# A change to a kernel

A Trainium2 kernel in Tile. Each change is traced through the code before it is run; then its result is given, and at the end why.

## The inputs

From the reference program:

~~~python
D_MODEL = 1024
BATCH = 1
SEQ = 128
DEPTH = 2
DEC_BATCH = 1
DEC_SEQ = 256
PAST_LEN = 128
GRID_W = 64
D_MIX = 1024
EPS = 1e-6
ROPE_THETA = 10000.0
NEG_INF = -1e30
N_MOD = 9
D_FF = 2816
QBLOCK = 128
H_A = 4
KV_A = 2
G_A = H_A // KV_A
HD_A = 64
WINDOW_A = 128
BLOCK_A = 128
H_B = 4
DK_B = 64
DV_B = 64
CHUNK_B = 16
H_C = 4
Q_LORA_C = 256
KV_LORA_C = 128
NOPE_C = 64
ROPE_C = 32
V_C = 64
POOL_WINDOWS = (2, 4, 8, 16)
POOL_GROUPS = 4
POOL_CH = 64
SPLIT_SIZES = (H_A * HD_A, KV_A * HD_A, KV_A * HD_A,
               H_B * DK_B, H_B * DV_B, H_B * DK_B, H_B * DK_B, H_B * DV_B,
               Q_LORA_C, KV_LORA_C, ROPE_C,
               POOL_GROUPS * POOL_CH)
SPLIT_POINTS = tuple(int(s) for s in np.cumsum(SPLIT_SIZES)[:-1])
D_IN = int(sum(SPLIT_SIZES))
kernel_name = "hybrid_prefix_diffusion_trunk_step"
~~~

The reference program's inputs, by name, type and shape:

~~~text
x_prompt: float32 [1, 128, 1024]
x_sample: float32 [1, 256, 1024]
c: float32 [1, 1024]
c_ctx: float32 [1024]
cache_attn_k: float32 [1, 2, 2, 128, 64]
cache_attn_v: float32 [1, 2, 2, 128, 64]
state_hgrn: float32 [1, 2, 2, 4, 64, 64]
cache_mla_ckv: float32 [1, 2, 128, 128]
cache_mla_krope: float32 [1, 2, 128, 32]
w_ada: float32 [2, 1024, 9216]
b_ada: float32 [2, 9216]
norm_sub: float32 [2, 3, 1024]
w_ffn_gate: float32 [2, 2, 1024, 2816]
w_ffn_up: float32 [2, 2, 1024, 2816]
w_ffn_down: float32 [2, 2, 2816, 1024]
w_in: float32 [2, 1024, 2464]
w_out: float32 [2, 1024, 1024]
attn_sink: float32 [2, 4]
hgrn_lb_logits: float32 [2, 2, 256]
hgrn_out_norm: float32 [2, 64]
mla_q_norm: float32 [2, 256]
mla_kv_norm: float32 [2, 128]
mla_w_uq: float32 [2, 256, 384]
mla_w_ukv: float32 [2, 128, 512]
pool_w: float32 [2, 4, 64, 64]
pool_scale: float32 [2, 256]
final_norm: float32 [1024]
~~~

## The kernel

This version passes the check below. Parts that the changes do not touch are left out, as marked.

~~~python
import numpy as np
import concourse.bass as bass
import concourse.tile as tile
from concourse import mybir
from concourse._compat import with_exitstack
F32 = mybir.dt.float32
F32R = mybir.dt.float32r
U8 = mybir.dt.uint8
AF = mybir.ActivationFunctionType
ALU = mybir.AluOpType
AX = mybir.AxisListType
PSUM = bass.MemoryType.PSUM
P = 128
D = 1024
KD = D // P
TP, TS = 128, 256
T = TP + TS
NL = 2
# ... lines 19 to 22 left out
OUT_PARTS = ((0, 1, 6, 7), (4, 5, 2, 3))
LOGEXP = "natural_log_exp_and_others"
O1, O2 = 8, 8 + TP + 8
PADT = O2 + TS + 8
@with_exitstack
def trunk(ctx, tc, a):
    nc = tc.nc
    V, S, G, PE = nc.vector, nc.scalar, nc.gpsimd, nc.tensor
    const = ctx.enter_context(tc.tile_pool(name="const", bufs=1))
    sb = ctx.enter_context(tc.tile_pool(name="sb", bufs=1))
    ps = ctx.enter_context(tc.tile_pool(name="ps", bufs=1, space=PSUM))
    cnt = [0]
    def nm(s):
        cnt[0] += 1
        return f"{s}_{cnt[0]}"
    def dbank(s):
        return ps.tile([P, 512], F32, tag="d", name=nm(s), bufs=2)
    def bank(s):
        return ps.tile([P, 512], F32, tag="b", name=nm(s), bufs=2)
    def hbank(s):
# ... lines 43 to 49 stand in the diff
            n = int(np.prod(sh))
            v = t[:, o:o + n]
            if len(sh) == 2:
                v = v.rearrange("p (a b) -> p a b", a=sh[0])
            elif len(sh) == 3:
                v = v.rearrange("p (a b c) -> p a b c", a=sh[0], b=sh[1])
            out.append(v)
            o += n
        assert o <= 2 * T, (s, o)
        return out if len(out) > 1 else out[0]
    def one(s, dt=F32):
        return sb.tile([P, T], dt, tag="one", name=nm(s), bufs=5)
    def tiny(grp, s, n):
        return sb.tile([P, 8], F32, tag="tiny" + grp, name=nm(s), bufs=8)[:, :n]
    def cload(name, shape):
# ... lines 65 to 70 stand in the diff
    S.activation(cpad[:, :, 0:2], cT, AF.Silu)
    ones = const.tile([P, P], F32, tag="ones", name="ones")
    V.memset(ones, 1.0)
    epsb = const.tile([P, 1], F32, tag="epsb", name="epsb")
    V.memset(epsb, EPS)
    mods = [const.tile([P, 72, 2], F32, tag=f"mod{l}", name=f"mod{l}") for l in range(NL)]
    def load_w(src, s):
        t = sb.tile([P, 1024], F32, tag="raw", name=nm("raw" + s), bufs=6)
        n = src.shape[-1]
        nc.sync.dma_start(out=t[:, :n], in_=src)
        return t[:, :n]
    def ada(l, n):
        acc = bank("ada")
        for k in range(KD):
            t = load_w(a["w_ada"][l, k * P:(k + 1) * P, n * D:(n + 1) * D], "ada")
            for g in range(4):
                PE.matmul(acc[32 * g:32 * g + 32, :256], cpad[:, k, :], t[:, g * 256:(g + 1) * 256],
                          start=(k == 0), stop=(k == KD - 1))
            yield
        row = sb.tile([P, 256], F32, tag="adarow", name=nm("adarow"), bufs=1)
        V.tensor_copy(row, acc[:, :256])
        tr = bank("adat")
        for j in range(2):
            PE.transpose(tr[:, j * P:(j + 1) * P], row[:, j * P:(j + 1) * P], ident)
        V.tensor_tensor(
            mods[l][:, n * 8:(n + 1) * 8, :].rearrange("p (g j) t -> p j g t", g=4),
            tr[:, :256].rearrange("p (j g t) -> p j g t", j=2, g=4)[:, :, :, 0:2],
            bada[:, l, n * 8:(n + 1) * 8].rearrange("p (g j) -> p j g", g=4).unsqueeze(3).to_broadcast([P, 2, 4, 2]),
            op=ALU.add)
    def coef(l, s):
        m = mods[l]
        at = const.tile([P, KD, 2], F32, tag=f"A{l}{s}", name=f"A{l}{s}")
        V.scalar_tensor_tensor(
            at, m[:, (3 * s + 1) * 8:(3 * s + 2) * 8, :], 1.0,
            norms[:, l, s, :].unsqueeze(2).to_broadcast([P, KD, 2]), op0=ALU.add, op1=ALU.mult)
        return at, m[:, 3 * s * 8:(3 * s + 1) * 8, :]
    def gate(l, s):
# ... lines 108 to 116 stand in the diff
        lo = sb.tile([P, 1024], F32R, tag="lo", name=nm("lo" + s), bufs=3)[:, :n]
        S.activation(hi, raw, AF.Copy)
        V.tensor_tensor(lo, raw, hi, op=ALU.subtract)
        return hi, lo
    def weights(src, s):
        return split_w(load_w(src, s), s)
    def mm3(out, w, o, x, first, last):
        wh, wl = w[0][:, o:o + P], w[1][:, o:o + P]
        PE.matmul(out, wh, x[0], start=first, stop=False)
        PE.matmul(out, wh, x[1], start=False, stop=False)
        PE.matmul(out, wl, x[0], start=False, stop=last)
    def split_act(src, hi, lo):
        S.activation(hi, src, AF.Copy)
        V.tensor_tensor(lo, src, hi, op=ALU.subtract)
    def rstd_of(dst, acc, n):
        S.activation(dst, acc, AF.Ln, bias=epsb, scale=1.0 / n)
        S.activation(dst, dst, AF.Exp, scale=-0.5)
        return dst
    class Sumsq:
        def __init__(self):
            self.n = 0
        def add(self, k):
            if self.n == 0:
                self.acc = one("ssq")
                S.activation(self.acc, x[k], AF.Square)
            else:
# ... lines 143 to 181 stand in the diff
            act = []
            for fi in range(HF):
# ... lines 184 to 213 stand in the diff
                for z, n in ((0, 6), (1, 5)):
                    src = a["w_dn"][l, i, half, j]
                    w = weights(src[:, :6 * P] if z == 0 else src[:, 6 * P:], "dn")
                    for o in range(n):
                        mm3(b[:, :T], w, o * P, act[fi], fi == 0, fi == HF - 1)
# ... lines 219 to 225 stand in the diff
        while any(k not in done for k in keys):
            yield None
    def run(streams):
        live = [[t0, i, g] for i, (t0, g) in enumerate(streams)]
        while live:
            live.sort(key=lambda e: e[:2])
# ... lines 232 to 234 left out
            except StopIteration:
                live.pop(0)
                continue
            if d is None:
                later = [o[0] for o in live if o is not e]
                assert later, "streams wait for each other"
# ... lines 241 to 247 stand in the diff
            sc = xbank("sc")
            for u in range(2):
                PE.matmul(sc[:, u, :nk], q_of(u, blk), k_of(u, blk), start=True, stop=True)
            if sink is not None and blk > 0:
# ... lines 252 to 269 stand in the diff
            V.reciprocal(sm, sm)
# ... lines 271 to 277 stand in the diff
                    PE.transpose(tr[:, i * P:(i + 1) * P], p[:, u, i * P:(i + 1) * P], ident)
                S.activation(pt[:, u, :nk], tr[:, :nk], AF.Copy)
            bo = bank("po")
            for u in range(2):
                for i, kt in enumerate(kts):
                    PE.matmul(bo[64 * u:64 * u + 64, :P], v_of(u, kt), pt[:, u, i * P:(i + 1) * P],
# ... lines 284 to 290 stand in the diff
        def put(name, v):
# ... lines 292 to 299 stand in the diff
        lw = sb.tile([P, 1792], F32, tag="lw", name=nm("lw"), bufs=1)
        nc.sync.dma_start(out=lw, in_=a["lw"][l])
        wuq = lw[:, :1024].rearrange("p (c h n) -> p c h n", c=2, h=4)
        wuk = lw[:, 1024:1280].rearrange("p (h n) -> p h n", h=4)
# ... lines 304 to 335 stand in the diff
                for jj in range(4):
                    for z in range(2):
                        j = 2 * jj + z
                        w = weights(a["w_out"][l, ph, jj, :, z * 512:(z + 1) * 512], "out")
                        b = dbank("out")
                        for n, k in enumerate(ks):
                            yield from wait(("mix", k))
# ... lines 343 to 411 stand in the diff
            return v[:, :, 0, :], v[:, :, 1, :]
        def flat(t):
            return t.rearrange("p a b -> p (a b)")
        A, B = slice(P, 2 * P), slice(2 * P, 3 * P)
        Pt, St = slice(0, P), slice(P, T)
        def hgrn(c):
            yield from wait("F")
# ... lines 419 to 431 left out
            yield from wait(("bq", c))
            scs = slot("H", "scs", (2, 3, P))
            def scores(lev, qe, ke):
                b2 = hbank("lev")
                for t3 in range(3):
                    ts = slice(t3 * P, (t3 + 1) * P)
# ... lines 438 to 450 left out
            for lev in range(7):
                m = 1 << lev
                nb = T // (2 * m)
                pl, pr = halves(flat(pp), m)
# ... lines 455 to 464 left out
                (ql, qr), (qel, qer), (kel, ker) = halves(q, m), halves(qe, m), halves(ke, m)
                (efl, efr), (ebl, ebr) = halves(e[:, 0, :], m), halves(e[:, 1, :], m)
                (kfl, _), (_, kbr) = halves(kk[:, 0, :], m), halves(kk[:, 1, :], m)
                V.tensor_tensor(qer, qr, efr, op=ALU.mult)
                V.tensor_tensor(qel, ql, ebl, op=ALU.mult)
                if lev == 0:
# ... lines 471 to 478 stand in the diff
                    (pfl, pfr), (sbl, sbr) = halves(pp[:, 0, :], 1), halves(ss[:, 1, :], 1)
                    (sfl, _), (_, pbr) = halves(ss[:, 0, :], 1), halves(pp[:, 1, :], 1)
                    n0, n1 = (nt[:, d, :].unsqueeze(2) for d in range(2))
                    V.tensor_copy(sfl, pfr)
                    V.tensor_copy(pbr, sbl)
                    V.tensor_tensor(n0, pfl, pfr, op=ALU.add)
                    V.tensor_tensor(n1, sbl, sbr, op=ALU.add)
                    V.tensor_copy(pfr, n0)
# ... lines 487 to 493 stand in the diff
            tl = tot[6]
            e = slot("H", "e", (2, T))
            S.activation(e[:, :, B], pp[:, :, B], AF.Exp)
            S.activation(e[:, :, A], ss[:, :, A], AF.Exp)
            S.activation(e[:, 0, Pt], ss[:, 0, Pt], AF.Exp)
            S.activation(e[:, 1, Pt], pp[:, 1, Pt], AF.Exp)
# ... lines 500 to 522 left out
            yield from wait("vn")
            vn = res["vn"]
# ... lines 525 to 535 left out
            so = slot("H", "so", (2, T))
            sq, r = so[:, 0, :], so[:, 1, :]
            S.activation(sq, bo[:, :T], AF.Square)
            g = gb[c][:, 0, :]
            V.tensor_tensor(g, bo[:, :T], g, op=ALU.mult)
            yield 3.0
# ... lines 542 to 548 stand in the diff
            for d in range(2):
                PE.transpose(bt[:, d * P:(d + 1) * P], kfin[:, d, :], ident)
            V.tensor_copy(flat(kft), bt[:, :256])
            bs = bank("st")
            for d in range(2):
                for u in range(2):
# ... lines 555 to 560 left out
        def mla():
            kx, ky = slice(64, 96), slice(96, 128)
            yield from wait("ckv")
            t, ckv = res["ckv"]
# ... lines 565 to 567 left out
            rstd_of(t[:, 1, :], bm[:, :T], P)
            V.scalar_tensor_tensor(ckv[:, :T], t[:, 0, :], kvnorm[:, l:l + 1], t[:, 1, :], op0=ALU.mult, op1=ALU.mult)
            G.dma_start(out=a["o_ckv"][l], in_=ckv[:, :TP])
            yield 3.0
            yield from wait("kr")
            kr = res["kr"]
            def keys(c):
                out = []
                for u in range(2):
                    kc = slot("M", "kc", (512,))
                    V.tensor_copy(kc[kx, :], kr[kx, :])
                    b = bank("kn")
                    PE.matmul(b[:64, :], wuk[:, 2 * c + u, :], ckv, start=True, stop=True)
                    S.activation(kc[:64, :], b[:64, :], AF.Copy)
                    out.append(kc)
                vc = slot("M", "vc", (4, P))
                b = bank("vc")
                for kt in range(4):
                    PE.matmul(b[:, kt * P:(kt + 1) * P], ckv[:, kt * P:(kt + 1) * P], wuv[:, c * P:(c + 1) * P],
                              start=True, stop=True)
                S.activation(flat(vc), b, AF.Copy)
                return out, vc
            kv = keys(0)
            yield 4.0
            yield from wait("cq")
            cq = res["cq"]
# ... lines 594 to 603 left out
            for c in range(2):
                if c == 1:
                    kv = keys(1)
                    yield 3.0
                kc, vc = kv
                qc = slot("M", "qc", (2, T))
                for u in range(2):
                    b = bank("uq")
                    for cc in range(2):
# ... lines 613 to 620 stand in the diff
                yield from attend("M", lambda u, blk: qc[:96, u, blk * P:(blk + 1) * P],
                                  lambda u, blk: kc[u][:96, 0:P] if blk == 0 else kc[u][:96, P:],
                                  lambda u, kt: vc[:, kt, u * 64:(u + 1) * 64],
                                  96 ** -0.5, lambda blk: qc[:, 0, blk * P:(blk + 1) * P])
                finish(4 + c, qc[:, 0, :])
# ... lines 626 to 632 stand in the diff
        def attention():
            for c in range(2):
                yield from wait(("aq", c))
                rope(qa[:, c, :])
                yield 1.5
            yield from wait("ak")
# ... lines 639 to 641 left out
            yield from wait("av")
            bt = bank("vt")
            for i in range(3):
                PE.transpose(bt[:, i * P:(i + 1) * P], res["av"][:, i * P:(i + 1) * P], ident)
            S.activation(va[:, 0:3, :].rearrange("p i v -> p (i v)"), bt[:, :T], AF.Copy)
            G.dma_start(out=a["o_v"][l], in_=va[:, 0, :])
            yield 1.0
            for c in range(2):
                yield from attend("A", lambda u, blk: qa[64 * u:64 * u + 64, c, blk * P:(blk + 1) * P],
                                  lambda u, blk: ka[64 * u:64 * u + 64, 0:P] if blk == 0 else ka[64 * u:64 * u + 64, P:],
                                  lambda u, kt: va[:, kt, 64 * u:64 * u + 64],
                                  0.125, lambda blk: qa[:, c, blk * P:(blk + 1) * P],
                                  sink=(l, slice(2 * c, 2 * c + 2)))
                finish(c, qa[:, c, :])
        def pool(c):
            yield from wait(("dh", c))
            dh, d2, d3 = res["dh", c], slot("M", "d2", (PADT,)), slot("M", "d3", (PADT,))
            def win(dst, src, w, s):
                n0, n1 = w, PADT - w
                G.tensor_tensor(dst[:, n0:n1], src[:, n0 - s[0]:n1 - s[0]], src[:, n0 + s[1]:n1 + s[1]], op=ALU.add)
            def mean(t, u):
                us, ns = slice(64 * u, 64 * u + 64), slice(O1, O2 + TS)
                G.tensor_tensor(d2[us, ns], t[us, ns], invc[us, c, ns], op=ALU.mult)
                G.tensor_tensor(d2[us, ns], d2[us, ns], dh[us, ns], op=ALU.subtract)
            win(d2, dh, 1, (1, 0))
            win(d3, d2, 2, (1, 1))
            if c == 1:
                win(d2, d3, 4, (2, 2))
                win(d3, d2, 8, (4, 4))
            mean(d2, 0)
            mean(d3, 1)
            yield 8.0
            b = bank("pl")
            for o, n, r in ((O1, TP, 0), (O2, TS, TP)):
                PE.matmul(b[:, r:r + n], wpl[:, c, :], d2[:, o:o + n], start=True, stop=True)
            S.activation(dh[:, :T], b[:, :T], AF.Copy, scale=pscale[:, l, c:c + 1])
            finish(6 + c, dh[:, :T])
            yield 1.0
# ... lines 680 to 705 stand in the diff
            later[name] = cload(name, shape)
        bm = const.tile([P, 8, P], U8, tag="bmask", name="bmask")
        for i in range(2):
            t = slot("M", "bmf", (4, P))
            nc.sync.dma_start(out=t, in_=a["bmask"][:, 4 * i:4 * i + 4, :])
            V.tensor_copy(bm[:, 4 * i:4 * i + 4, :], t)
        later["bmask"] = bm
    def lower_bounds():
        lbl = later["lb_logits"]
        def small(s):
            return const.tile([P, NL, 4], F32, tag=s, name=s)
        lbe, lb, lbc, ns = (small(s) for s in ("lbe", "lb", "lbc", "nsink"))
        lbm = const.tile([P, 4], F32, tag="lbm", name="lbm")
        V.tensor_tensor(lbm, lbl[:, 0, :], lbl[:, 1, :], op=ALU.max)
        V.tensor_tensor(lbe, lbl, lbm.unsqueeze(1).to_broadcast([P, NL, 4]), op=ALU.subtract)
# ... lines 721 to 723 left out
        V.tensor_tensor(lbe, lbe, lbm.unsqueeze(1).to_broadcast([P, NL, 4]), op=ALU.mult)
        V.tensor_tensor(lb[:, 0, :], lbe[:, 0, :], lbe[:, 0, :], op=ALU.subtract)
        V.tensor_tensor(lb[:, 1, :], lbe[:, 0, :], lbe[:, 1, :], op=ALU.add)
        V.tensor_tensor(lb[:, 1, :], lb[:, 1, :], lbe[:, 0, :], op=ALU.subtract)
        V.tensor_scalar(lbc, lb, -1.0, 1.0, op0=ALU.mult, op1=ALU.add)
# ... lines 729 to 771 stand in the diff
        V.scalar_tensor_tensor(y, x[k], fnorm[:, k:k + 1], rstd, op0=ALU.mult, op1=ALU.mult)
        nc.sync.dma_start(out=a["o_y"][:, k, :], in_=y)
_OUTS = {
    "o_y": (P, KD, T), "o_k": (NL, P, TP), "o_v": (NL, TP, P), "o_hgrn": (NL, 2, P, 2, 64),
    "o_ckv": (NL, P, TP), "o_kr": (NL, 32, TP),
# ... lines 777 to 779 left out
def _tables():
    f32 = np.float32
    def angles(dim):
        n = dim // 4
        inv = f32(10000.0) ** (-np.arange(n, dtype=f32) / f32(n))
        t = np.arange(TS)
        return np.concatenate([(t // 64).astype(f32)[:, None] * inv, (t % 64).astype(f32)[:, None] * inv], axis=1)
    c = {}
    ang = angles(64).T
# ... lines 789 to 798 stand in the diff
    c["blockones"] = (i[:, None] // 64 == i[None, :] // 64)
    c["amask"] = np.stack([np.where(i[None, :] <= i[:, None], 0, NEG), np.where(i[None, :] >= i[:, None], 0, NEG)], 1)
    inv = np.zeros((P, 2, PADT))
    for g, w in enumerate((2, 4, 8, 16)):
        for o, n in ((O1, TP), (O2, TS)):
# ... lines 804 to 808 left out
    xr = i[:, None] ^ i[None, :]
# ... lines 810 to 812 left out
def _layout(x_prompt, x_sample, c, c_ctx, cache_attn_k, cache_attn_v, state_hgrn, cache_mla_ckv, cache_mla_krope,
# ... lines 814 to 825 left out
    d["w_dn"] = dn.transpose(0, 1, 2, 5, 4, 3, 6).reshape(NL, 2, 2, KD, P, HF * P)
    sp = dict(zip(("aq", "ak", "av", "bq", "bi", "ff", "fb", "bg", "cq", "ckv", "ckr", "dh"),
                  np.split(w_in, np.cumsum([256, 128, 128, 256, 256, 256, 256, 256, 256, 128, 32])[:11], axis=2)))
    aq = sp["aq"].reshape(NL, D, 4, 64)[:, :, [0, 2, 1, 3]].reshape(NL, D, 256)
    kr = np.concatenate([sp["ckv"][..., 64:], sp["ckr"], _swap_cols(sp["ckr"], 16)], axis=2)
# ... lines 831 to 839 stand in the diff
    d["w_out"] = np.stack([wo[:, :, :, :, list(ks)] for ks in OUT_PARTS], axis=1).reshape(NL, 2, 4, P, 1024)
    d["sink"] = np.broadcast_to(attn_sink[:, [0, 2, 1, 3]], (P, NL, 4))
    d["lb_logits"] = hgrn_lb_logits.reshape(NL, 2, 2, P).transpose(3, 0, 1, 2).reshape(P, NL, 4)
    d["hgrn_norm"] = np.concatenate([hgrn_out_norm, hgrn_out_norm], axis=1).T
    d["q_norm"] = mla_q_norm.reshape(NL, 2, P).transpose(2, 0, 1)
# ... lines 845 to 864 left out
def kernel(**inputs):
# ... lines 866 to 884 left out
    ckv = r["o_ckv"].transpose(0, 2, 1)[None]
    kr = r["o_kr"].transpose(0, 2, 1)[None]
    out = (y[None, :TP], y[None, TP:], k, v, st, ckv, kr)
    return tuple(np.ascontiguousarray(o) for o in out)
~~~

## The check

Each version is built for the chip and then run in the instruction-level simulator with its race detector on. The run must end, and the outputs must be finite and agree with the reference within bounds. A version can fail by a data race, a semaphore race, a deadlock, NaN or inf, wrong values, a read of memory that it has not written, or a refusal by the build. The simulator fills memory that was never written with NaN and refuses most reads of bytes that still belong to an earlier tile. Tile gives a tile its slot at its first write; tiles of one tag take their slots in the order in which the code first writes them, while other ready work may be reordered; a deadlock over slots is found when the kernel is built. The race detector takes semaphore waits and drains, with what follows from them, as order. Queue order serves between TensorE's matmuls and transposes, except in the row-tile case below; on another engine it does not order a compute instruction's write after an earlier compute instruction's read, whatever the distance. It also counts as data races, when nothing orders them, two engines on one PSUM bank and 32-partition quadrant, reads included; two matmuls from different row tiles of one tiling mode into one bank and quadrant; and two Pool instructions in which different Q7 cores both read or both write the same 16 partitions, the cores being counted from each operand's start partition. A wait on an engine's compute instruction covers its earlier compute instructions. Most reads of SBUF or PSUM bytes last written under another tensor's name are refused, padding included.

## Change 1, to the kernel above

~~~diff
--- before.py
+++ after.py
@@ -43,7 +43,7 @@
         return ps.tile([P, 2, 512], F32, tag="hb", name=nm(s), bufs=1)
     def xbank(s):
         return ps.tile([P, 2, 512], F32, tag="xb", name=nm(s), bufs=1)
-    NSLOT = {"H": 16, "M": 9, "A": 5}
+    NSLOT = {"H": 15, "M": 15}
     def slot(grp, s, *shapes, dt=F32):
         t, o, out = sb.tile([P, 2 * T], dt, tag=grp, name=nm(s), bufs=NSLOT[grp]), 0, []
         for sh in shapes:
@@ -65,6 +65,9 @@
         t = const.tile(list(shape), F32, tag="c_" + name, name="c_" + name)
         nc.sync.dma_start(out=t, in_=a[name])
         return t
+    NX = T + 2
+    hh = const.tile([P, KD, NX], F32R, tag="hh", name="hh")
+    hl = const.tile([P, KD, NX], F32R, tag="hl", name="hl")
     cT = cload("cT", [P, KD, 2])
     cpad = const.tile([P, KD, 32], F32, tag="cpad", name="cpad")
     V.memset(cpad, 0.0)
@@ -108,9 +111,6 @@
         gt = const.tile([P, KD, 2], F32, tag=f"G{l}{s}", name=f"G{l}{s}")
         V.tensor_scalar(gt, mods[l][:, (3 * s + 2) * 8:(3 * s + 3) * 8, :], 1.0 if s == 1 else 0.5, None, op0=ALU.mult)
         return gt
-    def chain(units):
-        for l, n in units:
-            yield from ada(l, n)
     def split_w(raw, s):
         n = raw.shape[-1]
         hi = sb.tile([P, 1024], F32R, tag="hi", name=nm("hi" + s), bufs=3)[:, :n]
@@ -143,39 +143,37 @@
                 sq = one("sq")
                 S.activation(sq, x[k], AF.Square)
                 if self.n < KD - 1:
-                    V.tensor_tensor(self.acc, self.acc, sq, op=ALU.add)
+                    G.tensor_tensor(self.acc, self.acc, sq, op=ALU.add)
                 self.last = sq
             self.n += 1
         def end(self):
             b = bank("ms")
             PE.matmul(b[:, :T], ones, self.acc, start=True, stop=False)
             PE.matmul(b[:, :T], ones, self.last, start=False, stop=True)
-            return rstd_of(one("rstd"), b[:, :T], D)
+            return rstd_of(sb.tile([P, T], F32, tag="rstd", name=nm("rstd"), bufs=2), b[:, :T], D)
     def log_exp():
         tc.keep_in_program_order(S.preload_act_table_set(LOGEXP))
     def act_table(f):
         tc.keep_in_program_order(S.preload_act_table(f))
     GROUPS = ((0, slice(0, TP)), (1, slice(TP, T)))
-    def hidden(rstd, ab):
-        at, bt = ab
-        out = []
-        for k in range(KD):
-            xr = one("xr")
-            hi = sb.tile([P, T], F32R, tag=f"hh{k}", name=nm("hh"), bufs=1)
-            lo = sb.tile([P, T], F32R, tag=f"hl{k}", name=nm("hl"), bufs=1)
-            for g, cs in GROUPS:
-                V.scalar_tensor_tensor(xr[:, cs], x[k][:, cs], at[:, k, g:g + 1], rstd[:, cs],
-                                       op0=ALU.mult, op1=ALU.mult)
-                S.activation(hi[:, cs], xr[:, cs], AF.Identity, bias=bt[:, k, g:g + 1])
-                V.scalar_tensor_tensor(lo[:, cs], xr[:, cs], bt[:, k, g:g + 1], hi[:, cs],
-                                       op0=ALU.add, op1=ALU.subtract)
-            out.append((hi, lo))
-        return out
+    def shift(bt):
+        S.activation(hh[:, :, T:], bt, AF.Copy)
+        V.tensor_tensor(hl[:, :, T:], bt, hh[:, :, T:], op=ALU.subtract)
+    def scaled(k, at):
+        for g, cs in GROUPS:
+            S.activation(hh[:, k, cs], x[k][:, cs], AF.Copy, scale=at[:, k, g:g + 1])
+            V.scalar_tensor_tensor(hl[:, k, cs], x[k][:, cs], at[:, k, g:g + 1], hh[:, k, cs],
+                                   op0=ALU.mult, op1=ALU.subtract)
+    def normed(dst, b, rstd, f, ps=slice(0, P)):
+        sh = tiny("s", "sh", 2)
+        V.tensor_copy(sh[ps], b[ps, T:NX])
+        V.tensor_tensor(dst[ps], b[ps, :T], rstd[ps], op=ALU.mult)
+        for g, cs in GROUPS:
+            S.activation(dst[ps, cs], dst[ps, cs], f, bias=sh[ps, g:g + 1])
     def add_x(k, b, gt):
         for g, cs in GROUPS:
             V.scalar_tensor_tensor(x[k][:, cs], b[:, cs], gt[:, k, g:g + 1], x[k][:, cs], op0=ALU.mult, op1=ALU.add)
-    def ffn(l, i, h, side, hook=None):
-        s = 2 * i
+    def ffn(l, i, rstd, nxt, steps, hook=None):
         gt = None
         ssq = Sumsq()
         for half in range(2):
@@ -184,30 +182,30 @@
                 f = half * HF + fi
                 w = [weights(a["w_gu"][l, i, f, :, z * D:(z + 1) * D], "gu") for z in range(2)]
                 bg, bu = dbank("g"), dbank("u")
+                order = [(z, k) for z in range(2) for k in range(KD)]
                 if f == 0:
-                    for k in range(KD):
-                        for z, b in ((0, bg), (1, bu)):
-                            mm3(b[:, :T], w[z], k * P, h[k], k == 0, k == KD - 1)
-                else:
-                    for z, b in ((0, bg), (1, bu)):
-                        for k in range(KD):
-                            mm3(b[:, :T], w[z], k * P, h[k], k == 0, k == KD - 1)
-                sg = one("sg")
-                S.activation(sg, bg[:, :T], AF.Silu)
-                V.tensor_tensor(sg, sg, bu[:, :T], op=ALU.mult)
+                    order.sort(key=lambda zk: zk[1])
+                for z, k in order:
+                    mm3((bg, bu)[z][:, :NX], w[z], k * P, (hh[:, k, :], hl[:, k, :]), k == 0, k == KD - 1)
+                g, u, sh = one("g"), one("u"), tiny("s", "sh", 2)
+                normed(g, bg, rstd, AF.Silu)
+                V.tensor_copy(sh, bu[:, T:NX])
+                V.tensor_tensor(u, bu[:, :T], rstd, op=ALU.mult)
+                for q, cs in GROUPS:
+                    V.scalar_tensor_tensor(u[:, cs], u[:, cs], sh[:, q:q + 1], g[:, cs], op0=ALU.add, op1=ALU.mult)
                 if fi % 2 == 0:
                     ah = slot("H", "ah", (2, T), dt=F32R)
                     al = slot("H", "al", (2, T), dt=F32R)
                 act.append((ah[:, fi % 2, :], al[:, fi % 2, :]))
-                split_act(sg, *act[-1])
+                split_act(u, *act[-1])
                 if f == NF - 1:
                     log_exp()
                 if hook and f == 2:
                     hook()
-                for _ in range(3):
+                for _ in range(steps[0]):
                     next(side, None)
             if gt is None:
-                gt = gate(l, s)
+                gt = gate(l, 2 * i)
             for j in range(KD):
                 b = dbank("dn")
                 fi = 0
@@ -219,7 +217,11 @@
                         fi += 1
                 add_x(j, b, gt)
                 if half == 1:
+                    nxt(j)
                     ssq.add(j)
+                else:
+                    for _ in range(steps[1]):
+                        next(side, None)
         return ssq
     done = {}
     def wait(*keys):
@@ -241,7 +243,7 @@
                 e[0] = max(e[0], min(later)) + 0.01
             else:
                 e[0] += d
-    def attend(grp, q_of, k_of, v_of, scale, dst, sink=None):
+    def attend(tg, q_of, k_of, v_of, scale, dst, sink=None):
         for blk in range(3):
             kts = [0] if blk == 0 else [1, 2, 3]
             nk = len(kts) * P
@@ -252,18 +254,18 @@
                 cs = slice(P, 2 * P) if blk == 1 else slice(0, P)
                 V.tensor_tensor(sc[:, :, cs], sc[:, :, cs],
                                 amask[:, blk - 1, :].unsqueeze(1).to_broadcast([P, 2, P]), op=ALU.add)
-            mx, ng, sm = (tiny(grp, s, 2) for s in ("mx", "ng", "sm"))
+            mx, ng, sm = (tiny(tg, s, 2) for s in ("mx", "ng", "sm"))
             V.tensor_reduce(mx, sc[:, :, :nk], axis=AX.X, op=ALU.max)
             if sink is not None:
                 V.scalar_tensor_tensor(ng, mx, -scale, nsink[:, sink[0], sink[1]], op0=ALU.mult, op1=ALU.min)
             else:
                 V.tensor_scalar(ng, mx, -scale, None, op0=ALU.mult)
-            p = slot(grp, "p", (2, 3 * P))
+            p = slot("M", "p", (2, 3 * P))
             for u in range(2):
                 S.activation(p[:, u, :nk], sc[:, u, :nk], AF.Exp, scale=scale, bias=ng[:, u:u + 1],
                              accum_out=sm[:, u:u + 1])
             if sink is not None:
-                es = tiny(grp, "es", 2)
+                es = tiny(tg, "es", 2)
                 V.tensor_tensor(es, ng, sinkb[:, sink[0], sink[1]], op=ALU.add)
                 S.activation(es, es, AF.Exp)
                 V.tensor_tensor(sm, sm, es, op=ALU.add)
@@ -271,7 +273,7 @@
             for u in range(2):
                 V.tensor_scalar(p[:, u, :nk], p[:, u, :nk], sm[:, u:u + 1], None, op0=ALU.mult)
             yield 4.0
-            pt = slot(grp, "pt", (2, 3 * P))
+            pt = slot("M", "pt", (2, 3 * P))
             for u in range(2):
                 tr = bank("tr")
                 for i in range(len(kts)):
@@ -284,7 +286,7 @@
                               start=(i == 0), stop=(i == len(kts) - 1))
             S.activation(dst(blk), bo[:, :P], AF.Copy)
             yield 3.0
-    def mixers(l, h, gt):
+    def mixers(l, rstd, gt, nxt):
         done.clear()
         res = {}
         mix = {}
@@ -292,8 +294,7 @@
             done[name] = True
             res[name] = v
         def finish(j, src):
-            hi = sb.tile([P, T], F32R, tag=f"hh{j}", name=nm("mh"), bufs=1)
-            lo = sb.tile([P, T], F32R, tag=f"hl{j}", name=nm("ml"), bufs=1)
+            hi, lo = (t[:, i, :] for i, t in enumerate([slot("M", "mix", (2, T), dt=F32R)] * 2))
             split_act(src, hi, lo)
             mix[j] = (hi, lo)
             done["mix", j] = True
@@ -304,32 +305,14 @@
         wuv = lw[:, 1280:1536]
         wpl = lw[:, 1536:].rearrange("p (c n) -> p c n", c=2)
         ssq = Sumsq()
-        BLOCKS = ("ff", "fb", "bg", "aq", "akv", "bq", "nat", "dh", "ckv", "cq")
+        BLOCKS = ("ff", "fb", "bg", "bq", "aq", "akv", "ckv", "cq", "dh", "bi")
         def dense():
             for blk, name in enumerate(BLOCKS):
-                if name == "nat":
-                    w = [weights(a["w_in"][l, blk, :, z * 1024:(z + 1) * 1024], "in") for z in range(2)]
-                    vn = slot("H", "vn", (3, 256))
-                    for t3 in range(3):
-                        b = dbank("nat")
-                        ts = slice(t3 * P, (t3 + 1) * P)
-                        for k in range(KD):
-                            o = k % 4 * 256
-                            hh, hl = h[k]
-                            wh, wl = (t[:, o:o + 256] for t in w[k // 4])
-                            PE.matmul(b[:, :256], hh[:, ts], wh, start=(k == 0), stop=False)
-                            PE.matmul(b[:, :256], hl[:, ts], wh, start=False, stop=False)
-                            PE.matmul(b[:, :256], hh[:, ts], wl, start=False, stop=(k == KD - 1))
-                        S.activation(vn[:, t3, :], b[:, :256], AF.Copy)
-                        yield 2.7
-                    put("vn", vn)
-                    continue
                 for c in range(2):
                     w = weights(a["w_in"][l, blk, :, c * 1024:(c + 1) * 1024], "in")
                     b = dbank("in")
                     for k in range(KD):
-                        mm3(b[:, :T], w, k * P, h[k], k == 0, k == KD - 1)
-                    b = b[:, :T]
+                        mm3(b[:, :NX], w, k * P, (hh[:, k, :], hl[:, k, :]), k == 0, k == KD - 1)
                     take[name](c, b)
                     yield 4.0
             for ph, ks in enumerate(OUT_PARTS):
@@ -343,69 +326,88 @@
                             mm3(b[:, :T], w, n * P, mix[k], n == 0, n == 3)
                         add_x(j, b, gt)
                         if ph == 1:
+                            nxt(j)
                             ssq.add(j)
                         yield 2.0
         F = [slot("H", "F", (2, T)) for _ in range(2)]
         gb = [slot("H", "gb", (2, T)) for _ in range(2)]
-        qa = slot("A", "qa", (2, T))
-        ka = slot("A", "ka", (512,))
-        va = slot("A", "va", (4, P))
+        qa = slot("M", "qa", (2, T))
+        ka = slot("M", "ka", (512,))
+        va = slot("M", "va", (4, P))
         nc.sync.dma_start(out=ka[:, T:], in_=a["kcT"][l])
         nc.sync.dma_start(out=va[:, 3, :], in_=a["vc"][l])
         def take_f(d):
             def f(c, b):
-                S.activation(F[c][:, d, :], b, AF.Sigmoid)
+                normed(F[c][:, d, :], b, rstd, AF.Sigmoid)
             return f
         def take_g(c, b):
-            S.activation(gb[c][:, 0, :], b, AF.Sigmoid)
-            V.scalar_tensor_tensor(gb[c][:, 0, :], b, hnorm[:, l:l + 1], gb[c][:, 0, :], op0=ALU.mult, op1=ALU.mult)
+            g, t, sh = gb[c][:, 0, :], one("g"), tiny("s", "sh", 2)
+            V.tensor_copy(sh, b[:, T:NX])
+            V.tensor_tensor(t, b[:, :T], rstd, op=ALU.mult)
+            for q, cs in GROUPS:
+                S.activation(g[:, cs], t[:, cs], AF.Sigmoid, bias=sh[:, q:q + 1])
+                V.scalar_tensor_tensor(g[:, cs], t[:, cs], sh[:, q:q + 1], g[:, cs], op0=ALU.add, op1=ALU.mult)
             if c == 1:
                 log_exp()
                 put("F", True)
+        def take_bq(c, b):
+            normed(gb[c][:, 1, :], b, rstd, AF.Identity)
+            put(("bq", c), True)
+        def take_bi(c, b):
+            t = one("bi")
+            normed(t, b, rstd, AF.Identity)
+            if c == 0:
+                res["vn"] = slot("H", "vn", (3, 256))
+            bt = bank("vn")
+            for i in range(3):
+                PE.transpose(bt[:, i * P:(i + 1) * P], t[:, i * P:(i + 1) * P], ident)
+            S.activation(res["vn"][:, :, c * P:(c + 1) * P], bt[:, :T].rearrange("p (i v) -> p i v", i=3), AF.Copy)
+            if c == 1:
+                done["vn"] = True
         def take_aq(c, b):
-            S.activation(qa[:, c, :], b, AF.Copy)
+            normed(qa[:, c, :], b, rstd, AF.Identity)
             put(("aq", c), True)
         def take_akv(c, b):
             if c == 0:
-                S.activation(ka[:, :T], b, AF.Copy)
+                normed(ka[:, :T], b, rstd, AF.Identity)
                 put("ak", True)
             else:
                 av = one("av")
-                S.activation(av, b, AF.Copy)
+                normed(av, b, rstd, AF.Identity)
                 put("av", av)
-        def take_bq(c, b):
-            S.activation(gb[c][:, 1, :], b, AF.Copy)
-            put(("bq", c), True)
         def take_dh(c, b):
-            dh = slot("M", "dh", (PADT,))
+            dh, sh = slot("M", "dh", (PADT,)), tiny("s", "sh", 2)
             G.memset(dh, 0.0)
-            S.activation(dh[:, O1:O1 + TP], b[:, :TP], AF.Copy)
-            S.activation(dh[:, O2:O2 + TS], b[:, TP:], AF.Copy)
+            V.tensor_copy(sh, b[:, T:NX])
+            for g, cs in GROUPS:
+                d = dh[:, O1:O1 + TP] if g == 0 else dh[:, O2:O2 + TS]
+                V.tensor_tensor(d, b[:, cs], rstd[:, cs], op=ALU.mult)
+                S.activation(d, d, AF.Identity, bias=sh[:, g:g + 1])
             put(("dh", c), dh)
         def take_ckv(c, b):
             if c == 0:
                 t, ckv = slot("M", "ckraw", (2, T)), slot("M", "ckv", (512,))
                 nc.sync.dma_start(out=ckv[:, T:], in_=a["ckvT"][l])
-                S.activation(t[:, 0, :], b, AF.Copy)
+                normed(t[:, 0, :], b, rstd, AF.Identity)
                 put("ckv", (t, ckv))
             else:
-                kr = slot("M", "kr", (512,))
-                kx, ky = slice(64, 96), slice(96, 128)
+                kr, t = slot("M", "kr", (512,)), one("kr")
+                kx, ky, kxy = slice(64, 96), slice(96, 128), slice(64, 128)
                 nc.sync.dma_start(out=kr[kx, T:], in_=a["krT"][l])
-                S.activation(kr[kx, :TP], b[kx, :TP], AF.Copy)
+                normed(t, b, rstd, AF.Identity, kxy)
+                V.tensor_copy(kr[kx, :TP], t[kx, :TP])
                 G.dma_start(out=a["o_kr"][l], in_=kr[kx, :TP])
-                rt = one("rt")
-                V.tensor_tensor(kr[kx, TP:T], b[kx, TP:T], cosC[kx, :], op=ALU.mult)
-                V.tensor_tensor(rt[kx, :TS], b[ky, TP:T], sinC[ky, :], op=ALU.mult)
-                V.tensor_tensor(kr[kx, TP:T], kr[kx, TP:T], rt[kx, :TS], op=ALU.add)
+                V.tensor_tensor(kr[kx, TP:T], t[kx, TP:T], trigC[kx, :], op=ALU.mult)
+                V.tensor_tensor(t[kx, TP:T], t[ky, TP:T], trigC[ky, :], op=ALU.mult)
+                V.tensor_tensor(kr[kx, TP:T], kr[kx, TP:T], t[kx, TP:T], op=ALU.add)
                 put("kr", kr)
         def take_cq(c, b):
             if c == 0:
                 res["cq"] = slot("M", "cq", (2, T))
-            S.activation(res["cq"][:, c, :], b, AF.Copy)
+            normed(res["cq"][:, c, :], b, rstd, AF.Identity)
             if c == 1:
                 done["cq"] = True
-        take = {"ff": take_f(0), "fb": take_f(1), "bg": take_g, "aq": take_aq, "akv": take_akv, "bq": take_bq,
+        take = {"ff": take_f(0), "fb": take_f(1), "bg": take_g, "aq": take_aq, "akv": take_akv, "bq": take_bq, "bi": take_bi,
                 "dh": take_dh, "ckv": take_ckv, "cq": take_cq}
         def halves(t, m):
             v = t.rearrange("p (b z m) -> p b z m", z=2, m=m)
@@ -471,8 +473,8 @@
                     V.tensor_copy(kel, kfl)
                     V.tensor_copy(ker, kbr)
                 else:
-                    V.tensor_tensor(kel, kfl, efl, op=ALU.mult)
-                    V.tensor_tensor(ker, kbr, ebr, op=ALU.mult)
+                    G.tensor_tensor(kel, kfl, efl, op=ALU.mult)
+                    G.tensor_tensor(ker, kbr, ebr, op=ALU.mult)
                 scores(lev, qe, ke)
                 nt = tot[lev]
                 if lev == 0:
@@ -487,7 +489,7 @@
                     V.tensor_copy(sbl, n1)
                 else:
                     tv = flat(tot[lev - 1]).rearrange("p (b z) -> p b z", z=2)
-                    G.tensor_tensor(pr, pr, tv[:, :, 0:1].to_broadcast([P, 2 * nb, m]), op=ALU.add)
+                    V.tensor_tensor(pr, pr, tv[:, :, 0:1].to_broadcast([P, 2 * nb, m]), op=ALU.add)
                     V.tensor_tensor(sl, sl, tv[:, :, 1:2].to_broadcast([P, 2 * nb, m]), op=ALU.add)
                     V.tensor_tensor(flat(nt), tv[:, :, 0], tv[:, :, 1], op=ALU.add)
                 yield 4.0
@@ -542,7 +544,7 @@
             bm = bank("om")
             PE.matmul(bm[:, :T], bones, sq, start=True, stop=True)
             rstd_of(r, bm[:, :T], 64)
-            V.tensor_tensor(g, g, r, op=ALU.mult)
+            V.scalar_tensor_tensor(g, g, hnorm[:, l:l + 1], r, op0=ALU.mult, op1=ALU.mult)
             finish(2 + c, g)
             yield 2.0
             bt = bank("kft")
@@ -613,8 +615,8 @@
                         PE.matmul(b[:, :T], wuq[:, cc, 2 * c + u, :], cq[:, cc, :], start=(cc == 0), stop=(cc == 1))
                     S.activation(qc[:, u, :], b[:, :T], AF.Copy)
                 rt = slot("M", "rt", (2, TS))
-                V.tensor_tensor(rt[kx], qc[ky, :, TP:], sinC[ky, :].unsqueeze(1).to_broadcast([32, 2, TS]), op=ALU.mult)
-                V.tensor_tensor(qc[kx, :, TP:], qc[kx, :, TP:], cosC[kx, :].unsqueeze(1).to_broadcast([32, 2, TS]),
+                V.tensor_tensor(rt[kx], qc[ky, :, TP:], trigC[ky, :].unsqueeze(1).to_broadcast([32, 2, TS]), op=ALU.mult)
+                V.tensor_tensor(qc[kx, :, TP:], qc[kx, :, TP:], trigC[kx, :].unsqueeze(1).to_broadcast([32, 2, TS]),
                                 op=ALU.mult)
                 V.tensor_tensor(qc[kx, :, TP:], qc[kx, :, TP:], rt[kx], op=ALU.add)
                 yield 3.0
@@ -626,7 +628,7 @@
         def rope(dst):
             b = bank("rot")
             PE.matmul(b[:, :TS], rotm, dst[:, TP:T], start=True, stop=True)
-            t = slot("A", "rr", (TS,))
+            t = slot("M", "rr", (TS,))
             V.tensor_tensor(t, b[:, :TS], sinA, op=ALU.mult)
             V.tensor_tensor(dst[:, TP:T], dst[:, TP:T], cosA, op=ALU.mult)
             V.tensor_tensor(dst[:, TP:T], dst[:, TP:T], t, op=ALU.add)
@@ -680,26 +682,32 @@
         run([(0.0, dense()), (0.0, hgrn(0)), (20.0, hgrn(1)), (0.0, attention()), (0.0, mla()), (0.0, pool(0)),
              (0.0, pool(1))])
         return ssq
+    def chain(units):
+        for l, n in units:
+            yield from ada(l, n)
     side = chain([(0, 1), (0, 0)])
+    ident = cload("ident", [P, P])
+    for n in range(KD):
+        next(side)
+    bada = cload("b_ada", [P, NL, 72])
+    norms = cload("norm_sub", [P, NL, 3, KD])
     x = []
     for k in range(KD):
         x.append(const.tile([P, T], F32, tag=f"x{k}", name=f"x{k}"))
-    ident = cload("ident", [P, P])
-    for n in range(8):
-        next(side)
-    bada = cload("b_ada", [P, NL, 72])
-    norms = cload("norm_sub", [P, NL, 3, KD])
-    for k in range(KD):
         nc.sync.dma_start(out=x[k], in_=a["xT"][:, k, :])
         next(side)
     next(side, None)
+    log_exp()
+    at, bt = coef(0, 0)
     ssq = Sumsq()
     for k in range(KD):
+        scaled(k, at)
         ssq.add(k)
+    shift(bt)
     later = {}
     def load_later():
         for name, shape in (("final_norm", [P, KD]), ("blockones", [P, P]), ("rotm", [P, P]), ("cosA", [P, TS]),
-                            ("sinA", [P, TS]), ("cosC", [P, TS]), ("sinC", [P, TS]), ("amask", [P, 2, P]),
+                            ("sinA", [P, TS]), ("trigC", [P, TS]), ("amask", [P, 2, P]),
                             ("invc", [P, 2, PADT]), ("sink", [P, NL, 4]), ("lb_logits", [P, NL, 4]),
                             ("hgrn_norm", [P, NL]), ("q_norm", [P, NL, 2]), ("kv_norm", [P, NL]),
                             ("pool_scale", [P, NL, 2])):
@@ -729,43 +737,37 @@
         V.tensor_scalar(lb, lb, 2.0 ** -62, None, op0=ALU.max)
         V.tensor_scalar(ns, later["sink"], -1.0, None, op0=ALU.mult)
         later.update(lb=lb, lbc=lbc, nsink=ns)
-    def take_units(units):
-        for u in units:
-            for _ in ada(*u):
-                pass
-    log_exp()
+    side = chain([(0, 2), (0, 4), (0, 3), (0, 7), (0, 6), (0, 5), (0, 8), (1, 1), (1, 0), (1, 2), (1, 4), (1, 3), (1, 7),
+                  (1, 6), (1, 5), (1, 8)])
+    def before(l, s):
+        ab = []
+        def f(j):
+            if l < NL:
+                if not ab:
+                    ab.extend(coef(l, s))
+                    shift(ab[1])
+                scaled(j, ab[0])
+        return f
     rstd = ssq.end()
     act_table(AF.Silu)
-    h = hidden(rstd, coef(0, 0))
-    side = chain([(0, n) for n in range(2, 8)])
-    ssq = ffn(0, 0, h, side, load_later)
+    ssq = ffn(0, 0, rstd, before(0, 1), (2, 1), load_later)
     lower_bounds()
-    fnorm, bones, rotm, cosA, sinA, cosC, sinC, amask, invc = (later[s] for s in (
-        "final_norm", "blockones", "rotm", "cosA", "sinA", "cosC", "sinC", "amask", "invc"))
+    fnorm, bones, rotm, cosA, sinA, trigC, amask, invc = (later[s] for s in (
+        "final_norm", "blockones", "rotm", "cosA", "sinA", "trigC", "amask", "invc"))
     sinkb, hnorm, qnorm, kvnorm, pscale = (later[s] for s in ("sink", "hgrn_norm", "q_norm", "kv_norm", "pool_scale"))
     bmask, lb, lbc, nsink = (later[s] for s in ("bmask", "lb", "lbc", "nsink"))
-    fill = [[(0, 8)], [(1, 0)], [(1, 5)], [(1, 7)], [(1, 8)], []]
-    sides = [[(1, n) for n in range(1, 5)], [(1, 6)], []]
     for l in range(NL):
         if l > 0:
-            ab = coef(l, 0)
             rstd = ssq.end()
             act_table(AF.Silu)
-            take_units(fill.pop(0))
-            h = hidden(rstd, ab)
-            ssq = ffn(l, 0, h, chain(sides.pop(0)))
-        ab, gt = coef(l, 1), gate(l, 1)
+            ssq = ffn(l, 0, rstd, before(l, 1), (2, 1))
+        gt = gate(l, 1)
         rstd = ssq.end()
         act_table(AF.Sigmoid)
-        take_units(fill.pop(0))
-        h = hidden(rstd, ab)
-        ssq = mixers(l, h, gt)
-        ab = coef(l, 2)
+        ssq = mixers(l, rstd, gt, before(l, 2))
         rstd = ssq.end()
         act_table(AF.Silu)
-        take_units(fill.pop(0))
-        h = hidden(rstd, ab)
-        ssq = ffn(l, 1, h, chain(sides.pop(0)))
+        ssq = ffn(l, 1, rstd, before(l + 1, 0), (2, 1))
     rstd = ssq.end()
     for k in range(KD):
         y = one("y")
@@ -789,10 +791,7 @@
     c["cosA"] = np.tile(np.cos(ang), (4, 1))
     c["sinA"] = np.tile(np.concatenate([-np.sin(ang), np.sin(ang)]), (2, 1))
     ang = angles(32).T
-    c["cosC"] = np.zeros((P, TS))
-    c["cosC"][64:96] = np.tile(np.cos(ang), (2, 1))
-    c["sinC"] = np.zeros((P, TS))
-    c["sinC"][96:] = np.concatenate([-np.sin(ang), np.sin(ang)])
+    c["trigC"] = np.concatenate([np.zeros((64, TS)), np.tile(np.cos(ang), (2, 1)), -np.sin(ang), np.sin(ang)])
     i = np.arange(P)
     c["ident"] = np.eye(P)
     c["rotm"] = (i[:, None] == (i[None, :] ^ 32))
@@ -831,9 +830,8 @@
     def tr(*ws):
         w = np.concatenate(ws, axis=2).reshape(NL, KD, P, 2, P)
         return w.transpose(0, 2, 3, 1, 4).reshape(NL, P, 2048)
-    nat = sp["bi"].reshape(NL, KD, P, 256).transpose(0, 2, 1, 3).reshape(NL, P, 2048)
-    d["w_in"] = np.stack([tr(sp["ff"]), tr(sp["fb"]), tr(sp["bg"]), tr(aq), tr(sp["ak"], sp["av"]), tr(sp["bq"]), nat,
-                          tr(sp["dh"]), tr(sp["ckv"], kr), tr(sp["cq"])], axis=1)
+    d["w_in"] = np.stack([tr(sp["ff"]), tr(sp["fb"]), tr(sp["bg"]), tr(sp["bq"]), tr(aq), tr(sp["ak"], sp["av"]),
+                          tr(sp["ckv"], kr), tr(sp["cq"]), tr(sp["dh"]), tr(sp["bi"])], axis=1)
     wo = w_out.reshape(NL, 16, 64, D)
     wo = np.concatenate([wo[:, [0, 2, 1, 3]], wo[:, 4:]], axis=1).reshape(NL, KD, P, 4, 2, P)
     wo = wo.transpose(0, 3, 2, 4, 1, 5)
~~~

### Trace

1. Hunks in order.
- `NSLOT` goes from H 16, M 9, A 5 to H 15, M 15. Tag "A" goes.
- `hh`, `hl` become const [P,8,386] F32R, and the rotating `hh{k}`/`hl{k}` tiles go.
- `chain` moves. `Sumsq.add` uses Pool. `rstd` gets its own tag with 2 slots.
- `hidden` becomes `shift`, `scaled`, `normed`, so the norm is applied after the matmul and two extra columns carry the shift.
- `ffn` takes `rstd, nxt, steps` and uses the outer `side`.
- `attend` takes `p`, `pt` from tag "M".
- `finish` takes its hi/lo pair from tag "M".
- `BLOCKS` is reordered: ckv and cq come before dh, bi comes last, nat is gone.
- Most of the `take_*` functions use `normed`; `take_g` and `take_dh` write its steps out. `take_bi` transposes into `vn`.
- In hgrn, two ops go to Pool, one goes to Vector, and `hnorm` is folded into a later op.
- `trigC` replaces `cosC`/`sinC`. `rr` moves to tag "M".
- The prologue, the `side` list, the `before` callbacks and the layout of `w_in` change.

2. Space. `hh`+`hl` take 2·8·386·4 = 24704 bytes, against 16·1536 = 24576 before. The slots of 3072 bytes stay at 30. `rstd` adds 3072, "tinys" adds 256, and one table of 1024 goes. Growth is about 2.4 KiB. Some tiles are left out, so the total cannot be formed.

3. Arithmetic of the new norm. `scaled` writes x·at as hi and lo, `shift` writes bt into columns 384 and 385, and `normed` forms b[:, :T]·rstd + b[:, T+g]. That equals W(x·at·rstd + bt). The 386 columns fit a 512-column bank. `AF.Copy` with a [P,1] scale and `Identity` with a [P,1] bias are ordinary ACTIVATE operands. Values hold.

4. Are the mods written before each `coef` and `gate`? One unit of `chain` has 8 yields, so unit n (from 1) is complete at call 8n+1. An `ffn` makes 22·2 + 8 = 52 calls.
- (0,2) is done at call 9; the gate is read after 22.
- (0,4) and (0,3) are done by 25, and (0,5) by 49; they are read at 52.
- (0,8) is done at 57; it is read after 52+22 = 74.
- (1,1) and (1,0) are done by 73; they are read at 104.
- (1,2) is done at 81; it is read at 126.
- (1,5) is done at 121; it is read at 156.
- (1,8) is done at 129; it is read later still.

Each write is ahead of its read in the code.

5. Is `hh` overwritten too early? `nxt(j)` runs only under `if half == 1` or `if ph == 1`, after every matmul of that stage that reads `hh`. Tile tracks the write after the read. `add_x(j, b, gt)` stands before `nxt(j)`, so `scaled` reads the updated x[j]. This closes.

6. New operands. The Pool ops in `Sumsq.add` and at `kel`/`ker` touch SBUF only. `t[ky]` with `trigC[ky]` both start at partition 96. In `normed(..., kxy)` all operands start at 64. These are legal.

7. Tag "H". `ffn` needs 6 `ah` + 6 `al` = 12 of 15. In hgrn the slots of lines 419 to 464 are left out, so the peak is not fully printed. `vn` now comes last. No finding here.

8. Tag "M" now serves attention, mla, both pools and the eight `mix` tiles in 15 slots. The order of first writes follows `run`, which steps the stream with the smallest time. Dense chunk n runs at 4n: aq at 32 and 36, akv at 40 and 44, ckv at 48, kr at 52, cq at 56 and 60, dh at 64 and 68, bi at 72 and 76, out from 80.

9. Attention. Its last wait ends near 44, and `yield 1.0` gives 45. Each block of `attend` is `p`, `yield 4.0`, `pt`, `yield 3.0`. So c = 0 has `p` at 45, 52, 59 and ends at 66 with `finish(0, ...)`, which takes `mix0`. c = 1 has `p` at 66, 73, 80 and `pt` at 70, 77, 84; `finish(1, ...)` comes near 87. `qa`, `ka`, `va` are read until c = 1 is over. Lines 639 to 641 are left out and could shift this slightly.

10. Mla. `ckv` comes at 48, `kr` and `keys(0)` at 52 (two `kc`, one `vc`), `cq` from 56, `qc` after 60. `attend` for c = 0 runs from about 66 to 87. All that time `ckv` and `kr` wait for `keys(1)`, `cq` waits for the second `uq` matmuls, and `kc`, `kc`, `vc`, `qc` are in use. That is 7 slots, plus its own `p`. Lines 594 to 603 are left out; a yield there moves the start only.

11. Pools. `dh` and `d2` live on until after `yield 8.0`; `d3` is finished before it, because `mean(d3, 1)` writes into `d2`. `finish(6, ...)` comes at 72, `finish(7, ...)` at 76.

12. Count at time 68, before dh1: `qa`, `ka`, `va` 3; `mix0` 1; attention's `p` 1; mla 7; mla's `p` 1; `dh0` and `d2` 2. Sum 15. `dh1` is the sixteenth. Can something be released without a later M tile?
- Each `p` is released after its transposes are copied to `pt`, a later M tile.
- `d2` is read by the "pl" matmul, whose `bank` comes after the four "tr" banks of the two attends. Tag "b" has two slots, and a "tr" bank is freed only by the copy into `pt`.
- `dh0` is freed after `finish(6)`, which needs `mix6`.
- `mix0` is read by dense in the first part of `OUT_PARTS`, (0, 1, 6, 7), which also needs mixes 1, 6 and 7 to finish.

Nothing frees a slot.

13. Does the fault hang on the exact times? Take attention's `pt` at 77, with both pools finished: `qa`, `ka`, `va`, `p`, `pt` 5; `mix0`, `mix6`, `mix7` 3; mla's 7 and its `p` 1. Sum 16 against 15. The three mixes stay until the out matmuls have read them with `mix1`, which comes only after attention ends. Mla's c = 0 overlaps attention's c = 1 for some 20 units, so a shift of a few units does not remove this. The old limits agree with the count: 9 = `ckv`, `kr`, `cq`, `kc`, `kc`, `vc`, `qc`, `p`, `pt`, and 5 = `qa`, `ka`, `va`, `p`, `pt`. The old mixes lived in their own `hh{j}`/`hl{j}` tiles.

14. Remaining places. `act_table` and `log_exp` keep program order, and Sigmoid work ends at bg before `log_exp`. `w_in` is stacked in the order of `BLOCKS`. `take_bi` transposes channels to tokens, the layout that nat gave. No further fault appears.

15. Weighing. The shared "M" tag needs 16 slots or more while every holder waits for a later tile of the tag, and the builder finds that cycle before any run. The left-out lines could shift the interleaving, which leaves a small doubt. Forecast: a slot deadlock at build.

Verdict before the run: it deadlocks (chance of passing: 15 in 100).

### Result

The version deadlocked.

~~~text
DeadlockException: Deadlock detected!
Tile lw_1872_10962 (needed by I-10963, InstDMACopy from kernel.py::302) is waiting for a slot of tag 'lw' of pool 'sb' (bufs=1); all of that tag's slots are held by lw_516_3216.
Tile tr_758_4511 (needed by I-4512, InstMatmult from kernel.py::280) is waiting for a slot of tag 'b' of pool 'ps' (bufs=2); all of that tag's slots are held by ada_431_2644, tr_757_4508.
Tile dh_752_4489 (needed by I-4491, InstMemset from kernel.py::380) is waiting for a slot of tag 'M' of pool 'sb' (bufs=15); all of that tag's slots are held by ckv_650_4006, cq_694_4222, d2_734_4415, dh_728_4394, ka_522_3223, kc_676_4134, kc_678_4139, kr_667_4102, mix_736_4423, p_741_4434, p_747_4452, qa_521_3222, qc_730_4402, va_523_3224, vc_680_4144.
Tile sc_780_4598 (needed by I-4599, InstMatmult from kernel.py::252) is waiting for a slot of tag 'xb' of pool 'ps' (bufs=1); all of that tag's slots are held by sc_774_4579.
Tile hiout_858_4941 (needed by I-4943, InstActivation from kernel.py::118) is waiting for a slot of tag 'hi' of pool 'sb' (bufs=3); all of that tag's slots are held by hiout_811_4749, hiout_846_4886, hiout_854_4920.
Tile out_848_4890 (needed by I-4891, InstMatmult from kernel.py::125) is waiting for a slot of tag 'd' of pool 'ps' (bufs=2); all of that tag's slots are held by in_751_4464, out_813_4753.
Tile rawout_910_5169 (needed by I-5170, InstDMACopy from kernel.py::83) is waiting for a slot of tag 'raw' of pool 'sb' (bufs=6); all of that tag's slots are held by rawout_857_4939, rawout_866_4974, rawout_870_4995, rawout_878_5027, rawout_887_5062, rawout_891_5083.
If the tiles on a line above must be live at the same time, raise bufs= for their tag or give some of them another tag.
  line 876, in kernel: with tile.TileContext(nc) as tc:
~~~

## Trying a fix

Steps 12 and 13 found this fault. The message's line for dh_752 is their `dh1`: 15 slots of tag "M" are full, with mix_736 as `mix0`, p_741 and p_747 as the two `p` tiles, and dh_728 and d2_734 from the first pool. A repair must keep mla's key tiles out while attention holds its five.

~~~diff
--- before.py
+++ after.py
@@ -590,4 +590,5 @@
                 S.activation(flat(vc), b, AF.Copy)
                 return out, vc
+            yield from wait(("mix", 1))
             kv = keys(0)
             yield 4.0
~~~

Until attention ends, tag "M" holds at most attention's 5, `mix0`, `ckv`, `kr`, `cq` and the pools' 5, which is 14. Afterwards mla's 9 meet at most six mixes, 15; the first `OUT_PARTS` pass likely frees four before `finish(4, ...)`. No space is added. Risks are the left-out yields, tag "H" with 15 slots, and the held `ada` bank, which leaves the mixers one slot of tag "b". The counts make a pass more likely than not. Chance of passing: 68 in 100.

The patched version passed the check.

The run confirms that the wait before `keys(0)` removes the slot cycle; it was not run on a chip. The patch cures the fault. Its `wait` acts only on the order in which the code is traced, and it gives up the interleaving in code of `keys(0)` and the first mla `attend` with attention. "A repair must keep mla's key tiles out" is too strong: more room or fewer tiles in tag "M" would also serve. The counts 14 and 15 were not tested alone. The count of 14 does not name `ckraw`, `rr`, `mix2` and `mix3`; by the printed times the first two are done with before the pools start, and the two mixes come only after 76, when the pools hold little but their own mixes, so 14 likely stands. The `ada` bank stays held through the mixers of the first layer; other `steps`, or finishing the unit before the mixers, might free it (not run).

## Why change 1 failed

Deciding rule, from the section on the check: tiles of one tag are first written in code order. So a later `pt` stands behind the waiting `dh1`. The message gives `tr_757` and `ada_431` as the holders of the two "b" banks, with `tr_758` waiting. The second holder is the bank of a half-done side unit; the first likely waits for its copy into that `pt`. The next transpose gets no bank, so a `p` cannot be released.

Before the change attention had its own tag and the mixes had theirs. The old side list of the first `ffn`, six units, ended at call 49 of its 66, so no unit held a bank in the mixers.

On a chip. The build stops while the instructions are being ordered, so no program exists and nothing reaches a chip.

The trace in hindsight. The forecast was right. Step 12 decided it: its sixteenth tile and all fifteen holders match the message. One clause is false: "Each `p` is released after its transposes are copied to `pt`". The last reader of `p` is `PE.transpose`; the copy matters because a bank is missing. Step 12 also counts two "b" slots and overlooks that the `ada` unit keeps one. By step 4's own numbers unit 7, (0,8), starts at call 49 and the 52 calls of the first `ffn` end inside it. With both banks free the two transposes of one `p` could finish and `dh1` get a slot; the second pool's `d2` would then likely stall next (not run). The first result shows that the left-out lines 594 to 603 and 639 to 641 do not remove the overlap of steps 9 and 10. The patched version removes it in code order and passed; no second fault showed.

To carry over. When a change merges tile tags of interleaved streams or moves long-lived outputs into one, count the live tiles at the time of each first write, and list what must be written before any can be released, PSUM banks held by a half-done side generator included.
